# A change to a kernel

A Trainium2 kernel in raw Bass. Each change is traced through the code before it is run; then its result is given, and at the end why.

## The inputs

From the reference program:

~~~python
D_MODEL = 1024
BATCH = 1
SEQ = 256
DEPTH = 2
N_A = DEPTH // 2
N_B = DEPTH - N_A
N_DENSE = (DEPTH + 1) // 2
N_MOE = DEPTH // 2
GLA_HEADS = 4
GLA_DK = D_MODEL // 2 // GLA_HEADS
GLA_DV = D_MODEL // GLA_HEADS
GLA_QK = GLA_HEADS * GLA_DK
GLA_V = GLA_HEADS * GLA_DV
GLA_GATE_RANK = 16
GLA_GATE_NORM = 16.0
GLA_CHUNK = 64
GLA_IN = 2 * GLA_QK + GLA_V + GLA_GATE_RANK + GLA_V
SB_HEADS = 8
SB_HEAD_DIM = D_MODEL // SB_HEADS
SB_BLOCK = 128
FFN_DIM = 2816
N_EXPERTS = 8
TOP_K = 2
EXPERT_DIM = 3584
RMS_EPS = 1e-6
CTX_LEN = 256
GRID_W = 64
N_EVEN = (DEPTH + 1) // 2
N_ODD = DEPTH // 2
A_GROUPS = 4
A_GROUP_DIM = 128
A_WIDTH = A_GROUPS * A_GROUP_DIM
A_CHUNK = 128
B_HEADS = 4
B_HEAD_DIM = 128
B_WIDTH = B_HEADS * B_HEAD_DIM
B_CONV = 3
GDN_CHUNK = 64
AB_SPLITS = (A_WIDTH, 2 * A_WIDTH, 2 * A_WIDTH + 3 * B_WIDTH, 2 * A_WIDTH + 4 * B_WIDTH,
             2 * A_WIDTH + 4 * B_WIDTH + 2 * B_HEADS)
AB_IN = 2 * A_WIDTH + 4 * B_WIDTH + 4 * B_HEADS
C_HEADS = 8
def setup_inputs(seed=0):
    out = dict(first_inputs(seed))
    for name, value in second_inputs(seed + 1).items():
        if name != "x":
            out[name + "_2"] = value
    return out
def setup_inputs(seed=0):
    import zlib
    import numpy as np
    out = dict(_drawn_inputs(seed))
    spreads = {}
    factors = {'ada_b_2': 2.747,
     'norm1_g_2': 4.412,
     'norm2_g_2': 3.21,
     'a_ln_g_2': 8.0,
     'a_ln_b_2': 24.552,
     'b_norm_g_2': 8.0,
     'mla_q_norm_g_2': 8.0,
     'mla_kv_norm_g_2': 8.0,
     'final_g_2': 8.034}
    for name, (base, spread) in spreads.items():
        noise = np.random.default_rng([zlib.crc32(name.encode()), seed]).standard_normal(out[name].shape)
        drawn = base * np.exp(spread * noise) if base else spread * noise
        out[name] = __import__('jax').numpy.asarray(drawn.astype(out[name].dtype))
    for name, factor in factors.items():
        out[name] = (out[name] * factor).astype(out[name].dtype)
    return out
~~~

## The kernel

This version passes the check below. Parts that the changes do not touch are left out, as marked.

~~~python
from contextlib import ExitStack
import numpy as np
import concourse.bass as bass
from concourse import mybir
F32 = mybir.dt.float32
U32 = mybir.dt.uint32
ALU = mybir.AluOpType
ACT = mybir.ActivationFunctionType
AXX = mybir.AxisListType.X
P = 128
D = 1024
KT = D // P
SEQ = 256
TT = SEQ // P
TILE = 2048
RING = 7
# ... lines 17 to 19 left out
EXPERTS = 8
F_MOE = 3584 // P
TILES = 547
F_FFN = 2816 // P
FF = 2816
EPS = 1e-6
CAP = P
GH = 4
MH = 8
BANKS_PLAIN = [0, 1, 2, 3, 0, 1, 2]
BANKS_CONV = [0, 1, 2, 0, 1, 2, 1]
def since(pattern, s):
    n = len(pattern)
    return next(d for d in range(1, n + 1) if pattern[(s - d) % n] == pattern[s])
class Done:
    def __init__(self, sem, chain):
        self.sem, self.n, self.chain = sem, 0, chain
# ... lines 37 to 41 left out
def build(nc, stream, params, where, out):
    order = []
    n_tiles = stream.shape[0]
    width = params.shape[1]
    with ExitStack() as ctx:
# ... lines 47 to 50 left out
        ring = sb("ring", [P, RING, TILE])
        par = sb("par", [P, width])
        h = sb("h", [P, TT, D])
        cx = sb("cx", [P, TT, D])
        hT = sb("hT", [P, KT, 2 * SEQ])
        ARENA = 19968
        arena = sb("arena", [P, ARENA])
        ada = sb("ada", [P, 2, 48, 2])
        small = sb("small", [P, 512])
        ps = ctx.enter_context(nc.psum_tensor("ps", [P, 8, 512], F32))
# ... lines 61 to 66 left out
        tile_used = Done(sem("tile_used"), chain)
        pe_done = Done(sem("pe_done"), chain)
        act_done = Done(sem("act_done"), chain)
        dve_done = Done(sem("dve_done"), chain)
        pool_done = Done(sem("pool_done"), chain)
# ... lines 72 to 86 left out
        def link(eng, done, ins):
            eng.wait_ge(done.sem, done.by(ins))
        def c(name, a=0, b=None):
            off, n = where[name]
            return par[:, off + a:off + (n if b is None else b)]
        cur = [0]
        def reset(at=0):
            cur[0] = at
# ... lines 95 to 104 left out
        ident, ones = c("ident"), c("ones")
        block = ctx.enter_context(nc.Block())
# ... lines 107 to 115 left out
        def load_turns(sp, first, end):
            with sp.Fori(first, end) as turn:
                for s in range(RING):
                    sp.wait_ge(tile_used.sem, turn * RING + (s - RING + 1))
                    sp.dma_start(ring[:, s, :], stream[turn * RING + s]).then_inc(landed[s], 16)
        def weights(pe, kind=None):
# ... lines 122 to 132 left out
        def feature_tile(banks, src, tok0, ntok, kind=None):
# ... lines 134 to 147 left out
        def token_rows(banks, src, tok0, ktiles, cols=512, kper=4, kind=None):
# ... lines 149 to 160 left out
            return tile_used.n
        def inverse_root(pool, out_, in_):
            link(pool, pool_done, nc.gpsimd.tensor_tensor(out_, in_, half_pow[:, 0:in_.shape[1]], ALU.pow))
# ... lines 164 to 195 stand in the diff
                        pe.wait_ge(dve_done.sem, dve_done.n)
                        for j in range(4):
                            last = nc.tensor.transpose(ps[:, b, j * P:j * P + P],
# ... lines 199 to 205 stand in the diff
                        for dst, gain, shift in outs:
                            for j in range(4):
# ... lines 208 to 218 left out
        def copy_bank(b, dst, cols=slice(0, 512)):
            @block.vector
            def _(dve):
                dve.wait_ge(tile_used.sem, tile_used.n)
                dve.wait_ge(pe_done.sem, pe_done.n) if pe_done.n else None
                dve_done.by(nc.vector.tensor_copy(dst, ps[:, b, cols]))
                freed[b] = [(dve_done, dve_done.n)]
        def add_rows(banks, x, half, gate=None, scratch=None):
            @block.vector
            def _(dve):
                dve.wait_ge(tile_used.sem, tile_used.n)
                for n, b in enumerate(banks):
                    xs = x(n)[:, half * 512:half * 512 + 512]
# ... lines 232 to 238 left out
        def settle():
            @block.tensor
            def _(pe):
                after_all(pe)
        half_pow = small[:, 496:512]
        @block.scalar
        def _(act):
            for t in range(TT):
                act.dma_start(h[:, t, :], out["x"][t * P:t * P + P, :]).then_inc(x_in, 16)
        @block.gpsimd
        def _(pool):
            pool_done.by(nc.gpsimd.memset(half_pow, -0.5))
        for eng in (block.tensor, block.scalar, block.vector, block.gpsimd):
            @eng
            def _(e):
                e.wait_ge(params_in, 16)
                e.wait_ge(x_in, 16 * TT)
        @block.scalar
        def _(act):
            link(act, act_done, nc.scalar.activation(c("cond"), c("cond"), ACT.Silu))
# ... lines 259 to 280 left out
                def _(dve):
                    after_all(dve)
                    dve_done.by(nc.vector.tensor_copy(arow[:, n % 2, :], ps[0:2, 7, :]))
                yield
            @block.tensor
            def _(pe):
                after_all(pe)
                spread(pe, 23)
            @block.vector
            def _(dve):
                after_all(dve)
                dve_done.by(nc.vector.tensor_tensor(ada.rearrange("p l n c -> p (l n c)"), ps[:, 6, 0:192],
                                                    c("ada_b"), ALU.add))
# ... lines 294 to 296 left out
            def _(dve):
                after_all(dve)
                link(dve, dve_done, nc.vector.tensor_scalar(small[:, a:b_], small[:, a:b_], 1.0 / n, EPS,
                                                            ALU.mult, ALU.add))
            @block.gpsimd
            def _(pool):
                after_all(pool)
                inverse_root(pool, small[:, a + 16:b_ + 16], small[:, a:b_])
# ... lines 305 to 353 left out
            def _(dve):
                after_all(dve)
                dve_done.by(nc.vector.tensor_copy(glr[0:16, :], ps[0:16, 0, 0:SEQ]))
# ... lines 357 to 375 left out
            def _(dve):
                after_all(dve)
                dve_done.by(nc.vector.scalar_tensor_tensor(la, ps[:, 1:3, :], 0.0, tmp, ALU.min, ALU.subtract))
# ... lines 379 to 407 left out
            def _(act):
                after_all(act)
                link(act, act_done, nc.scalar.activation(expe, expe, ACT.Exp))
                link(act, act_done, nc.scalar.activation(de, bend, ACT.Exp))
            for n in range(2):
                feature_tile([2 + n, 2 + n], hT, 0, SEQ, "gla")
# ... lines 414 to 421 left out
                feature_tile([4 + n, 4 + n], hT, 0, SEQ, "gla")
# ... lines 423 to 438 left out
                feature_tile([b, b], hT, 0, SEQ, "gla")
# ... lines 440 to 526 left out
            def _(e):
                e.wait_ge(rest_in, 16 * (1 + TT))
# ... lines 529 to 578 left out
        def _(dve):
            dve_done.by(nc.vector.memset(small[:, 480:496], 0.0))
            dve.sem_inc(ffn_act, RING)
        reset()
        xs = take(TT, D)
        norm_T(h, [(hT, c("ffn0"), None)], 0, xs)
        reset()
        hid = take(F_FFN, SEQ)
        sg = take(RING, SEQ)
# ... lines 588 to 593 left out
        xs = take(TT, D)
# ... lines 595 to 597 left out
        xs = take(TT, D)
# ... lines 599 to 651 left out
            def _(dve):
                after_all(dve)
                dve_done.by(nc.vector.tensor_tensor(uu, uu, ps[:, b1, :], ALU.add))
            yield
            @block.scalar
            def _(act):
                after_all(act)
                act_done.by(nc.scalar.activation(uu, uu, ACT.Exp))
            yield
            @block.vector
            def _(dve):
                after_all(dve)
                dve_done.by(nc.vector.tensor_tensor(zs, uu, c("sb_mask"), ALU.mult))
# ... lines 665 to 674 left out
            def _(dve):
                after_all(dve)
                dve_done.by(nc.vector.tensor_copy(hT[:, hh, 0:SEQ], ps[:, b0, 0:SEQ]))
# ... lines 678 to 681 left out
        side_by_side([stick_lane(n) for n in range(SB_LANES)])
# ... lines 683 to 688 left out
        moe_silu = sem("moe_silu")
        moe_hid = sem("moe_hid")
        moe_y = sem("moe_y")
        moe_spread = sem("moe_spread")
        moe_place = sem("moe_place")
# ... lines 694 to 702 stand in the diff
        y = take(D)
        tmp = take(P)
        mark = cur[0]
# ... lines 706 to 713 left out
        gates = take(TT, EXPERTS)
# ... lines 715 to 737 left out
        def _(act):
            after_all(act)
            act_done.by(nc.scalar.activation(wsel[:, :, 1], wsel[:, :, 0], ACT.Exp))
# ... lines 741 to 779 left out
        flag_known = dve_done.n
# ... lines 781 to 786 stand in the diff
                                     start=True, stop=False, skip_group_check=True)
            for e in range(EXPERTS):
                for t in range(TT):
                    last = nc.tensor.transpose(ps[:, 4 + e // 2, (e % 2) * SEQ + t * P:(e % 2) * SEQ + t * P + P],
                                               pick[:, t, e, :], ident)
            pe_done.by(last)
# ... lines 793 to 816 stand in the diff
        turns_per = per // RING
        BODY = 2 * RING
        assert per % RING == 0 and nf % BODY == 0
        moe_t0 = tile_used.n
        slot = lambda k: (moe_t0 + k) % RING
        wait_of = lambda k: 16 * ((moe_t0 + k) // RING + 1)
# ... lines 823 to 836 stand in the diff
        def _(pe):
            after_all(pe)
            gather(pe, 0)
            with pe.Fori(0, EXPERTS) as e:
                with pe.Fori(0, nf // BODY) as g:
                    pe.wait_ge(moe_tokens, e + 1)
                    for s in range(BODY):
                        pe.wait_ge(landed[slot(s)], e * (16 * turns_per) + g * (16 * BODY // RING) + wait_of(s))
                        w = ring[:, slot(s), :].rearrange("p (k n) -> p k n", k=KT)
# ... lines 846 to 852 stand in the diff
                pe.wait_ge(moe_hid, e * nf + (nf + 2))
                gather(pe, e + 1)
                for half in range(2):
                    for d in range(kd):
                        k0 = nf + half * kd + d
# ... lines 858 to 864 stand in the diff
                pe.wait_ge(moe_y, e * 2 + 2)
# ... lines 866 to 873 stand in the diff
        def _(act):
            after_all(act)
            with act.Fori(0, EXPERTS) as e:
                with act.Fori(0, nf // BODY) as g:
# ... lines 878 to 888 stand in the diff
            dve.sem_inc(moe_hid, 2)
            dve.wait_ge(moe_gathered, 1)
            copy_tokens(dve)
            with dve.Fori(0, EXPERTS) as e:
                with dve.Fori(0, nf // BODY) as g:
# ... lines 894 to 902 stand in the diff
            pool.sem_inc(moe_spread, 1)
            with pool.Fori(0, EXPERTS) as e:
# ... lines 905 to 909 left out
        def _(dve):
            dve.wait_ge(moe_spread, EXPERTS + 1)
            for t in range(TT):
                ins = nc.vector.tensor_copy(h[:, t, :], ps[:, 2 * t:2 * t + 2, :].rearrange("p b n -> p (b n)"))
            dve.wait_ge(moe_tokens, EXPERTS + 1)
# ... lines 915 to 934 left out
        def _(sp):
            load_turns(sp, 1, moe_turn)
            with sp.If(flag_set(sp)):
# ... lines 938 to 940 left out
                with sp.Fori(0, EXPERTS * per // 2) as i:
                    for s in range(2):
                        sp.wait_ge(over_used, i * 2 + (s + 1))
                        sp.dma_start(oring[:, s, :], stream[i * 2 + (moe_t0 + s)]).then_inc(over_landed[s], 16)
# ... lines 945 to 1007 left out
        def _(dve):
            dve_done.by(nc.vector.tensor_copy(small[:, 480:481], small[:, 481:482]))
# ... lines 1010 to 1025 left out
        def modulation(layer, which, gain, streams=2):
            out_ = []
            @block.vector
            def _(dve):
                after_all(dve)
                for s in range(2):
                    shift = ada[:, layer, 24 * which:24 * which + 8, s]
                    scale = ada[:, layer, 24 * which + 8:24 * which + 16, s]
                    dst = mod[:, s, :]
# ... lines 1035 to 1038 left out
        def gate_rows(layer, which, dst, diag, streams=(0, 1)):
# ... lines 1040 to 1049 left out
                def _(pe):
                    after_all(pe)
                    pe_done.by(nc.tensor.matmul(ps[:, n, :], ones, diag[:, n, :, :].rearrange("p a b -> p (a b)"),
                                                start=True, stop=True))
            for n, (s, q) in enumerate(groups):
                @block.scalar
# ... lines 1056 to 1066 stand in the diff
        vn = take(T4, 512)
        qT, kT = take(GH, 512), take(GH, 512)
        kt, vt = take(T4, GH * P), take(T4, GH * P)
        gT = take(GH, 512)
        settle()
        for n in range(2):
            feature_tile([2 * n, 2 * n + 1], hT, 0, 512)
            for i in range(2):
                @block.scalar
                def _(act):
                    act.wait_ge(tile_used.sem, tile_used.n)
# ... lines 1078 to 1080 left out
        for t in range(T4):
            @block.scalar
            def _(act):
                act.wait_ge(tile_used.sem, tile_used.n)
                act_done.by(nc.scalar.activation(vn[:, t, :], ps[:, 4 + t, :], ACT.Gelu,
                                                 accum_out=small[:, 8 + t:9 + t]))
# ... lines 1087 to 1123 left out
            def _(dve):
                for t in range(T4):
                    last = nc.vector.tensor_tensor(vn[:, t, :], vn[:, t, :], c("ln_b"), ALU.add)
                dve_done.by(last)
# ... lines 1128 to 1131 left out
                def _(pe):
                    after_all(pe)
                feature_tile([6, 7], hT, 0, 512)
                @block.scalar
                def _(act):
                    after_all(act)
                    for i in range(2):
                        act_done.by(nc.scalar.activation(gT[:, 2 * n + i, :], ps[:, 6 + i, :], ACT.Silu))
# ... lines 1140 to 1151 left out
            def _(dve):
                after_all(dve)
                link(dve, dve_done, nc.vector.tensor_copy(abv.rearrange("p t n -> p (t n)"), ps[:, 6, 0:64]))
                dve_done.by(nc.vector.tensor_tensor(lal, abv[:, :, 0:8], bc8(c("dt_bias")), ALU.add))
# ... lines 1156 to 1182 left out
                def _(pe):
                    after_all(pe)
# ... lines 1185 to 1286 left out
        PAIR = 2
# ... lines 1288 to 1290 left out
        both = lambda m: m.unsqueeze(1).to_broadcast([P, PAIR, P])
# ... lines 1292 to 1309 left out
        def _(dve):
            after_all(dve)
            nc.vector.memset(osum, 0.0)
            dve_done.by(nc.vector.tensor_copy(gcs.rearrange("p t n -> p (t n)"), ps[:, 0, 0:32]))
        @block.scalar
        def _(act):
            after_all(act)
            act_done.by(nc.scalar.activation(bgs, gcs, ACT.Exp))
        @block.vector
        def _(dve):
            after_all(dve)
            dve_done.by(nc.vector.tensor_tensor(bgs, bgs, beta, ALU.mult))
# ... lines 1322 to 1333 left out
            def _(dve):
                after_all(dve)
                dve_done.by(nc.vector.memset(S, 0.0))
# ... lines 1337 to 1412 left out
                    def _(act):
                        after_all(act)
                        act_done.by(nc.scalar.activation(lab, ps[:, ba, lo], ACT.Copy))
# ... lines 1416 to 1464 left out
                def _(act):
                    after_all(act)
                    act_done.by(nc.scalar.activation(vnew, ps[:, bb, lo], ACT.Copy))
# ... lines 1468 to 1487 left out
        side_by_side([delta_pair(d, pair) for d in range(2) for pair in range(2)])
# ... lines 1489 to 1498 left out
        def _(dve):
            after_all(dve)
            link(dve, dve_done, nc.vector.tensor_scalar(small[:, 24:40], small[:, 8:24], 1.0 / P, EPS,
                                                        ALU.mult, ALU.add))
        @block.gpsimd
        def _(pool):
            after_all(pool)
            inverse_root(pool, small[:, 8:24], small[:, 24:40])
# ... lines 1507 to 1513 left out
        for hh in range(GH):
# ... lines 1515 to 1521 left out
            def _(dve):
                after_all(dve)
                dve_done.by(nc.vector.scalar_tensor_tensor(yT[:, 4 + hh, :], ps[:, hh, :], c("b_norm"),
                                                           gT[:, hh, :], ALU.mult, ALU.mult))
# ... lines 1526 to 1545 left out
        def _(dve):
            dve.sem_inc(conv_side, 2 * RING)
            dve.sem_inc(conv_hid, RING)
        def conv_feed_forward(layer, ntok):
# ... lines 1550 to 1560 left out
            def _(pe):
                after_all(pe)
                def up(g, s):
# ... lines 1564 to 1571 left out
                    last.then_inc(tile_used.sem, 1)
                turns(pe, nf, looped, up)
            @block.scalar
            def _(act):
                after_all(act)
                def gate(g, s):
                    b = BANKS_CONV[s]
                    act.wait_ge(tile_used.sem, g * RING + (t0 + s + 1))
# ... lines 1580 to 1584 left out
                    nc.scalar.activation(cg[:, b, :], cg[:, b, :], ACT.Silu).then_inc(conv_silu, 1)
# ... lines 1586 to 1613 left out
        def second_ffn(layer, both):
            nonlocal hT
            reset()
# ... lines 1617 to 1633 stand in the diff
        kr2 = take(T4, P)
# ... lines 1635 to 1660 stand in the diff
            x1, x2 = src[:, :, 0:32], src[:, :, 32:64]
            nc.vector.tensor_tensor(a_, x1, cos, ALU.mult)
            link(dve, dve_done, nc.vector.tensor_tensor(b_, x2, sin, ALU.mult))
            link(dve, dve_done, nc.vector.tensor_tensor(dst[:, :, 0:32], a_, b_, ALU.subtract))
# ... lines 1665 to 1775 stand in the diff
            b0, b1 = 2 * lane, 2 * lane + 1
            st = small[:, 64 + 8 * lane:72 + 8 * lane]
            for hh in range(lane, MH, MLA_LANES):
                ro = 64 * (hh % 2)
                for t in range(TT):
# ... lines 1781 to 1787 stand in the diff
                    yield
# ... lines 1789 to 1795 left out
                    def _(act):
                        after_all(act)
                        act_done.by(nc.scalar.activation(pp, ps[:, b0, :], ACT.Exp, bias=st[:, 1:2], scale=scale,
                                                         accum_out=st[:, 2:3]))
# ... lines 1800 to 1828 left out
                def _(dve):
                    after_all(dve)
                    dve_done.by(nc.vector.tensor_copy(oT[:, hh, :], ps[:, b0, 0:SEQ]))
                yield
        side_by_side([latent_lane(n) for n in range(MLA_LANES)])
        @block.vector
        def _(dve):
            after_all(dve)
            dve_done.by(nc.vector.tensor_copy(hT[:, :, 0:SEQ], oT))
# ... lines 1838 to 1840 left out
            def _(e):
                after_all(e)
# ... lines 1843 to 1847 left out
        def _(sp):
            load_turns(sp, moe_turn, n_tiles // RING)
            for t in range(n_tiles // RING * RING, n_tiles):
                sp.wait_ge(tile_used.sem, t - RING + 1)
                sp.dma_start(ring[:, t % RING, :], stream[t]).then_inc(landed[t % RING], 16)
# ... lines 1853 to 1857 left out
def weight_stream(i, order):
    tiles = []
# ... lines 1860 to 1863 left out
    def rows(w, col, cols=512, kper=4):
# ... lines 1865 to 1867 left out
        for k0 in range(0, k, kper):
            t = np.zeros((kper, P, wide), np.float32)
            part = wk[k0:k0 + kper]
# ... lines 1871 to 1880 left out
    of_ada, tiles[:] = list(tiles), []
    w = i["gla_w_in"][0]
    span(w, 0, 1024)
# ... lines 1884 to 1891 stand in the diff
    for f in range(F_FFN):
# ... lines 1893 to 1910 left out
    def conv_ffn(layer):
        for f in range(F_FFN):
            features(i["ffn_w_up_2"][layer], f * P, FF + f * P)
# ... lines 1914 to 1928 stand in the diff
def parameters(i):
# ... lines 1930 to 1981 left out
        before = (j < k) if d == 0 else (j > k)
# ... lines 1983 to 1996 left out
    where, at = {"first": sum(out[name].shape[1] for name in early)}, 0
# ... lines 1998 to 2000 left out
    return np.concatenate(list(out.values()), axis=1).astype(f32), where
def kernel(**inputs):
# ... lines 2003 to 2013 left out
    aps = {n: nc.dram_tensor(n, a, F32, kind="ExternalInput").ap() for n, a in shapes.items()}
    out = nc.dram_tensor("out_0", (SEQ, D), F32, kind="ExternalOutput").ap()
    order = build(nc, aps["in_stream"], aps["in_params"], where,
                  {"x": aps["in_x"], "ctx": aps["in_ctx"], "out": out})
# ... lines 2018 to 2020 left out
~~~

## The check

Each version is built for the chip and then run in the instruction-level simulator with its race detector on. The run must end, and the outputs must be finite and agree with the reference within bounds. A version can fail by a data race, a semaphore race, a deadlock, NaN or inf, wrong values, a read of memory that it has not written, or a refusal by the build. The simulator fills memory that was never written with NaN and refuses most reads of bytes that still belong to an earlier tile. The race detector takes semaphore waits and drains, with what follows from them, as order. Queue order serves between TensorE's matmuls and transposes, except in the row-tile case below; on another engine it does not order a compute instruction's write after an earlier compute instruction's read, whatever the distance. It also counts as data races, when nothing orders them, two engines on one PSUM bank and 32-partition quadrant, reads included; two matmuls from different row tiles of one tiling mode into one bank and quadrant; and two Pool instructions in which different Q7 cores both read or both write the same 16 partitions, the cores being counted from each operand's start partition. A wait on an engine's compute instruction covers its earlier compute instructions. Most reads of SBUF or PSUM bytes last written under another tensor's name are refused, padding included.

## Change 1, to the kernel above

~~~diff
--- before.py
+++ after.py
@@ -164,32 +164,32 @@
         def norm_T(*args):
             for _ in norm_T_steps(*args):
                 pass
-        def norm_T_steps(x, outs, tok0, scratch):
+        def norm_T_steps(x, outs, tok0, scratch, bank0=0, at=0):
             for t in range(TT):
                 @block.scalar
                 def _(act):
                     after_all(act)
                     link(act, act_done, nc.scalar.activation(scratch[:, t, :], x[:, t, :], ACT.Square,
-                                                             accum_out=small[:, t:t + 1]))
+                                                             accum_out=small[:, at + t:at + t + 1]))
             yield
             @block.vector
             def _(dve):
                 dve.wait_ge(act_done.sem, act_done.n)
-                link(dve, dve_done, nc.vector.tensor_scalar(small[:, 2:4], small[:, 0:2], 1.0 / D, EPS,
+                link(dve, dve_done, nc.vector.tensor_scalar(small[:, at + 2:at + 4], small[:, at:at + 2], 1.0 / D, EPS,
                                                             ALU.mult, ALU.add))
             @block.gpsimd
             def _(pool):
                 pool.wait_ge(dve_done.sem, dve_done.n)
-                inverse_root(pool, small[:, 4:6], small[:, 2:4])
+                inverse_root(pool, small[:, at + 4:at + 6], small[:, at + 2:at + 4])
             yield
             for t in range(TT):
                 @block.vector
                 def _(dve):
                     dve.wait_ge(pool_done.sem, pool_done.n)
                     link(dve, dve_done, nc.vector.tensor_scalar(scratch[:, t, :], x[:, t, :],
-                                                                small[:, 4 + t:5 + t], None, ALU.mult))
+                                                                small[:, at + 4 + t:at + 5 + t], None, ALU.mult))
                 for q in range(2):
-                    b = (2 * t + q) % 4
+                    b = bank0 + (2 * t + q) % 4
                     @block.tensor
                     def _(pe):
                         claim(pe, b)
@@ -199,7 +199,7 @@
                                                        scratch[:, t, (4 * q + j) * P:(4 * q + j + 1) * P], ident)
                         pe_done.by(last)
                 for q in range(2):
-                    b = (2 * t + q) % 4
+                    b = bank0 + (2 * t + q) % 4
                     @block.vector
                     def _(dve):
                         dve.wait_ge(pe_done.sem, pe_done.n - 1 + q)
@@ -694,9 +694,9 @@
         reset()
         xn = take(TT, D)
         norm_T(h, [(hT, c("ffn1"), None)], 0, xn)
-        hid = take(F_MOE, P)
-        sg = take(2, P)
-        hTe = take(KT, P)
+        hid = take(F_MOE, CAP)
+        sg = take(2, CAP)
+        hTe = take(KT, CAP)
         pick = take(TT, EXPERTS + 1, P)
         place = take(EXPERTS, SEQ)
         placed = take(SEQ)
@@ -781,6 +781,19 @@
         @block.tensor
         def _(pe):
             after_all(pe)
+            for e in range(EXPERTS):
+                for t in range(TT):
+                    last = nc.tensor.matmul(ps[:, 4, e:e + 1], pick[:, t, e, :], gates[:, t, e:e + 1],
+                                            start=(t == 0), stop=(t == TT - 1))
+            pe_done.by(last)
+        slot_gate = small[:, 280:280 + EXPERTS]
+        @block.vector
+        def _(dve):
+            after_all(dve)
+            dve_done.by(nc.vector.tensor_copy(slot_gate, ps[:, 4, 0:EXPERTS]))
+        @block.tensor
+        def _(pe):
+            after_all(pe)
             for t in range(TT):
                 for half in range(2):
                     nc.tensor.matmul(ps[:, 2 * t + half, :], ident, h[:, t, half * 512:half * 512 + 512],
@@ -793,24 +806,8 @@
         @block.vector
         def _(dve):
             after_all(dve)
-            dve_done.by(nc.vector.tensor_copy(place.rearrange("p e t -> p (e t)"),
-                                              ps[:, 4:8, :].rearrange("p b n -> p (b n)")))
-        for e in range(EXPERTS):
-            @block.vector
-            def _(dve):
-                after_all(dve)
-                nc.vector.tensor_copy(sg[:, 0, :], gates[:, 0, e:e + 1].to_broadcast([P, P]))
-                dve_done.by(nc.vector.tensor_copy(sg[:, 1, :], gates[:, 1, e:e + 1].to_broadcast([P, P])))
-            @block.tensor
-            def _(pe):
-                after_all(pe)
-                for t in range(TT):
-                    last = nc.tensor.matmul(ps[:, 4, t * P:t * P + P], sg[:, t, :], ident, start=True, stop=True)
-                pe_done.by(last)
-            @block.vector
-            def _(dve):
-                after_all(dve)
-                dve_done.by(nc.vector.tensor_tensor(place[:, e, :], place[:, e, :], ps[:, 4, 0:SEQ], ALU.mult))
+            dve_done.by(nc.vector.tensor_tensor(place, ps[:, 4:8, :].rearrange("p b (e t) -> p (b e) t", e=2),
+                                                slot_gate.unsqueeze(2).to_broadcast([P, EXPERTS, SEQ]), ALU.mult))
         nf = F_MOE
         kd = nf // 4
         per = nf + 2 * kd
@@ -823,14 +820,14 @@
         def gather(pe, e):
             for k in range(KT):
                 for t in range(TT):
-                    last = nc.tensor.matmul(ps[:, 4 + k // 4, (k % 4) * P:(k % 4) * P + P],
+                    last = nc.tensor.matmul(ps[:, 4 + k // 4, (k % 4) * P:(k % 4) * P + CAP],
                                             xn[:, t, k * P:k * P + P],
-                                            pick[:, t, bass.ds(e, 1), :].rearrange("p a n -> p (a n)"),
+                                            pick[:, t, bass.ds(e, 1), 0:CAP].rearrange("p a n -> p (a n)"),
                                             start=(t == 0), stop=(t == TT - 1), skip_group_check=True)
             last.then_inc(moe_gathered, 1)
         def copy_tokens(dve):
             for k in range(KT):
-                last = nc.vector.tensor_scalar(hTe[:, k, :], ps[:, 4 + k // 4, (k % 4) * P:(k % 4) * P + P],
+                last = nc.vector.tensor_scalar(hTe[:, k, :], ps[:, 4 + k // 4, (k % 4) * P:(k % 4) * P + CAP],
                                                c("ffn1")[:, k:k + 1], None, ALU.mult)
             last.then_inc(moe_tokens, 1)
         @block.tensor
@@ -846,7 +843,7 @@
                         pe.wait_ge(moe_hid, e * nf + g * BODY + (s + 1))
                         for half in range(2):
                             for k in range(KT):
-                                last = nc.tensor.matmul(ps[:, 4 + s % 2, half * P:half * P + P],
+                                last = nc.tensor.matmul(ps[:, 4 + s % 2, half * P:half * P + CAP],
                                                         w[:, k, half * P:half * P + P], hTe[:, k, :],
                                                         start=(k == 0), stop=(k == KT - 1), skip_group_check=True)
                         last.then_inc(tile_used.sem, 1)
@@ -858,7 +855,7 @@
                         pe.wait_ge(landed[slot(k0)], e * (16 * turns_per) + wait_of(k0))
                         w = ring[:, slot(k0), :].rearrange("p (k n) -> p k n", k=4)
                         for j in range(4):
-                            last = nc.tensor.matmul(ps[:, 6 + half, :], hid[:, 4 * d + j, :], w[:, j, :],
+                            last = nc.tensor.matmul(ps[0:CAP, 6 + half, :], hid[:, 4 * d + j, :], w[:, j, :],
                                                     start=(d == j == 0), stop=(d == kd - 1 and j == 3),
                                                     skip_group_check=True)
                         last.then_inc(tile_used.sem, 1)
@@ -866,8 +863,8 @@
                 pe.wait_ge(moe_place, e + 1)
                 for half in range(2):
                     for t in range(TT):
-                        last = nc.tensor.matmul(ps[:, 2 * t + half, :], placed[:, t * P:t * P + P],
-                                                y[:, half * 512:half * 512 + 512], start=False, stop=False,
+                        last = nc.tensor.matmul(ps[:, 2 * t + half, :], placed[0:CAP, t * P:t * P + P],
+                                                y[0:CAP, half * 512:half * 512 + 512], start=False, stop=False,
                                                 skip_group_check=True)
                 last.then_inc(moe_spread, 1)
         @block.scalar
@@ -878,11 +875,7 @@
                     for s in range(BODY):
                         act.wait_ge(tile_used.sem, e * per + g * BODY + (moe_t0 + s + 1))
                         act.wait_ge(moe_hid, e * nf + g * BODY + (s + 1))
-                        nc.scalar.activation(sg[:, s % 2, :], ps[:, 4 + s % 2, 0:P], ACT.Silu).then_inc(moe_silu, 1)
-                for half in range(2):
-                    act.wait_ge(tile_used.sem, e * per + (moe_t0 + nf + (half + 1) * kd))
-                    nc.scalar.activation(y[:, half * 512:half * 512 + 512], ps[:, 6 + half, :],
-                                         ACT.Copy).then_inc(moe_y, 1)
+                        nc.scalar.activation(sg[:, s % 2, :], ps[:, 4 + s % 2, 0:CAP], ACT.Silu).then_inc(moe_silu, 1)
         @block.vector
         def _(dve):
             after_all(dve)
@@ -894,9 +887,13 @@
                     for s in range(BODY):
                         dve.wait_ge(moe_silu, e * nf + g * BODY + (s + 1))
                         nc.vector.tensor_tensor(hid[:, g * BODY + s, :], sg[:, s % 2, :],
-                                                ps[:, 4 + s % 2, P:2 * P], ALU.mult).then_inc(moe_hid, 1)
+                                                ps[:, 4 + s % 2, P:P + CAP], ALU.mult).then_inc(moe_hid, 1)
                 dve.wait_ge(moe_gathered, e + 2)
                 copy_tokens(dve)
+                for half in range(2):
+                    dve.wait_ge(tile_used.sem, e * per + (moe_t0 + nf + (half + 1) * kd))
+                    nc.vector.tensor_copy(y[0:CAP, half * 512:half * 512 + 512],
+                                          ps[0:CAP, 6 + half, :]).then_inc(moe_y, 1)
         @block.gpsimd
         def _(pool):
             after_all(pool)
@@ -1056,11 +1053,12 @@
                 def _(act):
                     after_all(act) if n == 0 else None
                     act_done.by(nc.scalar.activation(dst[:, s, q * 512:q * 512 + 512], ps[:, n, :], ACT.Copy))
-        reset()
-        xs = take(TT, D)
+        def norm_both(context, latent):
+            reset()
+            side_by_side([norm_T_steps(cx, [(hT, *context)], 0, take(TT, D)),
+                          norm_T_steps(h, [(hT, *latent)], SEQ, take(TT, D), 4, 440)])
         (sc_l, sh_l), (sc_c, sh_c) = modulation(0, 0, c("norm1_0"))
-        norm_T(cx, [(hT, sc_c, sh_c)], 0, xs)
-        norm_T(h, [(hT, sc_l, sh_l)], SEQ, xs)
+        norm_both((sc_c, sh_c), (sc_l, sh_l))
         reset()
         T4 = 4
         uT = take(4, 512)
@@ -1617,17 +1615,15 @@
             xs = take(TT, D)
             (sc_l, sh_l), (sc_c, sh_c) = modulation(layer, 1, c(f"norm2_{layer}"))
             if both:
-                norm_T(cx, [(hT, sc_c, sh_c)], 0, xs)
-            norm_T(h, [(hT, sc_l, sh_l)], SEQ if both else 0, xs)
+                norm_both((sc_c, sh_c), (sc_l, sh_l))
+            else:
+                norm_T(h, [(hT, sc_l, sh_l)], 0, xs)
             reset()
             hid = conv_feed_forward(layer, 512 if both else 256)
             gated_out(layer, 1, hid, 4 if both else 2, F_FFN)
         second_ffn(0, True)
-        reset()
-        xs = take(TT, D)
         (sc_l, sh_l), (sc_c, sh_c) = modulation(1, 0, c("norm1_1"))
-        norm_T(cx, [(hT, sc_c, sh_c)], 0, xs)
-        norm_T(h, [(hT, sc_l, sh_l)], SEQ, xs)
+        norm_both((sc_c, sh_c), (sc_l, sh_l))
         reset()
         zkv = take(T4, 320)
         zq = take(TT, 384)
@@ -1635,26 +1631,16 @@
         ckvT = take(2, 512)
         krT = take(512)
         cqT = take(3, SEQ)
-        settle()
-        token_rows([0, 1, 2, 3], hT, 0, KT, cols=320)
-        for t in range(T4):
-            copy_bank(t, zkv[:, t, :], slice(0, 320))
-        token_rows([4, 5], hT, SEQ, KT, cols=384)
-        for t in range(TT):
-            copy_bank(4 + t, zq[:, t, :], slice(0, 384))
-        mark = cur[0]
-        sq = take(384)
-        @block.scalar
-        def _(act):
-            after_all(act)
-            for t in range(T4):
-                link(act, act_done, nc.scalar.activation(sq[:, 0:256], zkv[:, t, 0:256], ACT.Square,
-                                                         accum_out=small[:, 8 + t:9 + t]))
-            for t in range(TT):
-                link(act, act_done, nc.scalar.activation(sq, zq[:, t, :], ACT.Square,
-                                                         accum_out=small[:, 12 + t:13 + t]))
-        rstd_of((8, 12), 256)
-        rstd_of((12, 14), 384)
+        qnT = take(MH, SEQ)
+        qr = take(TT, 512)
+        qrT = take(4, SEQ)
+        ra, rb = take(8, 32), take(8, 32)
+        v = take(T4, D)
+        MLA_LANES = 4
+        lane_pp = [take(512) for _ in range(MLA_LANES)]
+        lane_pT = [take(T4, SEQ) for _ in range(MLA_LANES)]
+        knT = [hT[:, n, :] for n in range(MH)]
+        oT = qnT
         def rotate(dve, dst, src, t, n, a_, b_):
             cos = c("cos", 32 * t, 32 * t + 32).unsqueeze(1).to_broadcast([P, n, 32])
             sin = c("sin", 32 * t, 32 * t + 32).unsqueeze(1).to_broadcast([P, n, 32])
@@ -1665,111 +1651,172 @@
             nc.vector.tensor_tensor(a_, x2, cos, ALU.mult)
             link(dve, dve_done, nc.vector.tensor_tensor(b_, x1, sin, ALU.mult))
             link(dve, dve_done, nc.vector.tensor_tensor(dst[:, :, 32:64], a_, b_, ALU.add))
-        ra, rb = take(8, 32), take(8, 32)
-        @block.vector
-        def _(dve):
-            after_all(dve)
-            for t in range(T4):
-                link(dve, dve_done, nc.vector.tensor_scalar(zkv[:, t, 0:256], zkv[:, t, 0:256],
-                                                            small[:, 24 + t:25 + t], None, ALU.mult))
-                kr = zkv[:, t, 256:320].unsqueeze(1)
-                if t < 2:
-                    link(dve, dve_done, nc.vector.tensor_copy(kr2[:, t, 0:64], zkv[:, t, 256:320]))
-                else:
-                    rotate(dve, kr2[:, t, 0:64].unsqueeze(1), kr, t - 2, 1, ra[:, 0:1, :], rb[:, 0:1, :])
-                link(dve, dve_done, nc.vector.tensor_copy(kr2[:, t, 64:128], kr2[:, t, 0:64]))
-            for t in range(TT):
-                link(dve, dve_done, nc.vector.tensor_scalar(zq[:, t, :], zq[:, t, :],
-                                                            small[:, 28 + t:29 + t], None, ALU.mult))
-        @block.tensor
-        def _(pe):
-            after_all(pe)
-            for t in range(T4):
+        def key_lane():
+            sq = lane_pp[0]
+            ka, kb = (lane_pp[2][:, a:a + 32].unsqueeze(1) for a in (0, 32))
+            @block.tensor
+            def _(pe):
+                after_all(pe)
+            token_rows([0, 1, 2, 3], hT, 0, KT, cols=320, kind="keys")
+            @block.vector
+            def _(dve):
+                after_all(dve)
+                for t in range(T4):
+                    dve_done.by(nc.vector.tensor_copy(zkv[:, t, :], ps[:, t, 0:320]))
+            @block.scalar
+            def _(act):
+                after_all(act)
+                for t in range(T4):
+                    link(act, act_done, nc.scalar.activation(sq[:, 0:256], ps[:, t, 0:256], ACT.Square,
+                                                             accum_out=small[:, 8 + t:9 + t]))
+            yield
+            rstd_of((8, 12), 256)
+            yield
+            @block.vector
+            def _(dve):
+                after_all(dve)
+                for t in range(T4):
+                    nc.vector.tensor_scalar(zkv[:, t, 0:256], zkv[:, t, 0:256], small[:, 24 + t:25 + t], None,
+                                            ALU.mult)
+                nc.vector.tensor_copy(kr2[:, 0:2, 0:64], zkv[:, 0:2, 256:320])
+                for t in range(2, T4):
+                    rotate(dve, kr2[:, t, 0:64].unsqueeze(1), zkv[:, t, 256:320].unsqueeze(1), t - 2, 1, ka, kb)
+                dve_done.by(nc.vector.tensor_copy(kr2[:, :, 64:128], kr2[:, :, 0:64]))
+            yield
+            @block.tensor
+            def _(pe):
+                after_all(pe)
+                for t in range(T4):
+                    for k in range(2):
+                        nc.tensor.transpose(ps[:, k, t * P:t * P + P], zkv[:, t, k * P:k * P + P], ident)
+                    last = nc.tensor.transpose(ps[:, 2, t * P:t * P + P], kr2[:, t, :], ident)
+                pe_done.by(last)
+            yield
+            @block.vector
+            def _(dve):
+                after_all(dve)
                 for k in range(2):
-                    nc.tensor.transpose(ps[:, k, t * P:t * P + P], zkv[:, t, k * P:k * P + P], ident)
-                last = nc.tensor.transpose(ps[:, 2, t * P:t * P + P], kr2[:, t, :], ident)
-            for t in range(TT):
+                    nc.vector.tensor_scalar(ckvT[:, k, :], ps[:, k, :], c("kv_n")[:, k:k + 1], None, ALU.mult)
+                dve_done.by(nc.vector.tensor_copy(krT, ps[:, 2, :]))
+            yield
+            for what in range(2):
+                for part in range(2):
+                    @block.tensor
+                    def _(pe):
+                        after_all(pe)
+                        w = (weights(pe, "keys") if part == 0 else ring[:, tile_used.n % RING, :])
+                        w = w.rearrange("p (k n) -> p k n", k=2)
+                        for b in range(4):
+                            i = 4 * part + b
+                            for k in range(2):
+                                if what == 0:
+                                    lhs, rhs = w[:, k, i * P:i * P + P], ckvT[:, k, :]
+                                else:
+                                    t, n = i // 2, i % 2
+                                    lhs, rhs = ckvT[:, k, t * P:t * P + P], w[:, k, n * 512:n * 512 + 512]
+                                last = nc.tensor.matmul(ps[:, b, :], lhs, rhs, start=(k == 0), stop=(k == 1))
+                        (tile_used if part == 1 else pe_done).by(last)
+                    def copy(eng_copy, done, banks):
+                        for b in banks:
+                            i = 4 * part + b
+                            dst = knT[i] if what == 0 else v[:, i // 2, (i % 2) * 512:(i % 2) * 512 + 512]
+                            done.by(eng_copy(dst, ps[:, b, :]))
+                    @block.vector
+                    def _(dve):
+                        after_all(dve)
+                        copy(nc.vector.tensor_copy, dve_done, (0, 1))
+                    @block.scalar
+                    def _(act):
+                        after_all(act)
+                        copy(lambda o, x: nc.scalar.activation(o, x, ACT.Copy), act_done, (2, 3))
+                yield
+        def query_lane():
+            sq = lane_pp[1]
+            @block.tensor
+            def _(pe):
+                after_all(pe)
+            token_rows([4, 5], hT, SEQ, KT, cols=384, kind="queries")
+            @block.vector
+            def _(dve):
+                after_all(dve)
+                for t in range(TT):
+                    dve_done.by(nc.vector.tensor_copy(zq[:, t, :], ps[:, 4 + t, 0:384]))
+            @block.scalar
+            def _(act):
+                after_all(act)
+                for t in range(TT):
+                    link(act, act_done, nc.scalar.activation(sq[:, 0:384], ps[:, 4 + t, 0:384], ACT.Square,
+                                                             accum_out=small[:, 12 + t:13 + t]))
+            yield
+            rstd_of((12, 14), 384)
+            yield
+            @block.vector
+            def _(dve):
+                after_all(dve)
+                for t in range(TT):
+                    last = nc.vector.tensor_scalar(zq[:, t, :], zq[:, t, :], small[:, 28 + t:29 + t], None, ALU.mult)
+                dve_done.by(last)
+            yield
+            @block.tensor
+            def _(pe):
+                after_all(pe)
+                for t in range(TT):
+                    for k in range(3):
+                        last = nc.tensor.transpose(ps[:, 4 + k, t * P:t * P + P], zq[:, t, k * P:k * P + P], ident)
+                pe_done.by(last)
+            yield
+            @block.vector
+            def _(dve):
+                after_all(dve)
                 for k in range(3):
-                    last = nc.tensor.transpose(ps[:, 3 + k, t * P:t * P + P], zq[:, t, k * P:k * P + P], ident)
-            pe_done.by(last)
-        @block.vector
-        def _(dve):
-            after_all(dve)
-            for k in range(2):
-                nc.vector.tensor_scalar(ckvT[:, k, :], ps[:, k, :], c("kv_n")[:, k:k + 1], None, ALU.mult)
-            nc.vector.tensor_copy(krT, ps[:, 2, :])
-            for k in range(3):
-                last = nc.vector.tensor_scalar(cqT[:, k, :], ps[:, 3 + k, 0:SEQ], c("q_n")[:, k:k + 1], None,
-                                               ALU.mult)
-            dve_done.by(last)
-        reset(mark)
-        qnT = take(MH, SEQ)
-        qr = take(TT, 512)
-        qrT = take(4, SEQ)
-        ra, rb = take(8, 32), take(8, 32)
-        knT = hT.rearrange("p k t -> p (k t)").rearrange("p (h t) -> p h t", h=MH)
-        v = take(T4, D)
-        MLA_LANES = 4
-        lane_pp = [take(512) for _ in range(MLA_LANES)]
-        lane_pT = [take(T4, SEQ) for _ in range(MLA_LANES)]
-        oT = qnT
-        settle()
-        for n in range(2):
-            @block.tensor
-            def _(pe):
-                w = weights(pe).rearrange("p (k n) -> p k n", k=4)
-                claim(pe, 6, 7)
-                for i in range(4):
-                    for k in range(3):
-                        last = nc.tensor.matmul(ps[:, 6 + i // 2, (i % 2) * SEQ:(i % 2) * SEQ + SEQ],
-                                                w[:, k, i * P:i * P + P], cqT[:, k, :],
-                                                start=(k == 0), stop=(k == 2))
-                tile_used.by(last)
-            for i in range(2):
-                copy_bank(6 + i, qnT[:, 4 * n + 2 * i:4 * n + 2 * i + 2, :].rearrange("p h t -> p (h t)"))
-        token_rows([0, 1], cqT, 0, 3)
-        @block.vector
-        def _(dve):
-            after_all(dve)
-            for t in range(TT):
-                rotate(dve, qr[:, t, :].rearrange("p (h n) -> p h n", h=8),
-                       ps[:, t, :].rearrange("p (h n) -> p h n", h=8), t, 8, ra, rb)
-        @block.tensor
-        def _(pe):
-            after_all(pe)
-            for k in range(4):
+                    last = nc.vector.tensor_scalar(cqT[:, k, :], ps[:, 4 + k, 0:SEQ], c("q_n")[:, k:k + 1], None,
+                                                   ALU.mult)
+                dve_done.by(last)
+            yield
+            @block.tensor
+            def _(pe):
+                after_all(pe)
+            token_rows([4, 5], cqT, 0, 3, kind="queries")
+            yield
+            @block.vector
+            def _(dve):
+                after_all(dve)
                 for t in range(TT):
-                    last = nc.tensor.transpose(ps[:, 2 + k // 2, (k % 2) * SEQ + t * P:(k % 2) * SEQ + t * P + P],
-                                               qr[:, t, k * P:k * P + P], ident)
-            pe_done.by(last)
-        @block.vector
-        def _(dve):
-            after_all(dve)
-            dve_done.by(nc.vector.tensor_copy(qrT.rearrange("p k t -> p (k t)"), ps[:, 2:4, :]))
-        settle()
-        @block.tensor
-        def _(pe):
-            w = weights(pe).rearrange("p (k n) -> p k n", k=2)
-            for i in range(MH):
-                for k in range(2):
-                    last = nc.tensor.matmul(ps[:, i, :], w[:, k, i * P:i * P + P], ckvT[:, k, :],
-                                            start=(k == 0), stop=(k == 1))
-            tile_used.by(last)
-        for i in range(MH):
-            copy_bank(i, knT[:, i, :])
-        @block.tensor
-        def _(pe):
-            w = weights(pe).rearrange("p (k n) -> p k n", k=2)
-            claim(pe, *range(8))
-            for t in range(T4):
-                for n in range(2):
-                    for k in range(2):
-                        last = nc.tensor.matmul(ps[:, 2 * t + n, :], ckvT[:, k, t * P:t * P + P],
-                                                w[:, k, n * 512:n * 512 + 512], start=(k == 0), stop=(k == 1))
-            tile_used.by(last)
-        for t in range(T4):
+                    rotate(dve, qr[:, t, :].rearrange("p (h n) -> p h n", h=8),
+                           ps[:, 4 + t, :].rearrange("p (h n) -> p h n", h=8), t, 8, ra, rb)
             for n in range(2):
-                copy_bank(2 * t + n, v[:, t, n * 512:n * 512 + 512])
+                @block.tensor
+                def _(pe):
+                    if n:
+                        after_all(pe)
+                    w = weights(pe, "queries").rearrange("p (k n) -> p k n", k=4)
+                    for i in range(4):
+                        for k in range(3):
+                            last = nc.tensor.matmul(ps[:, 6 + i // 2, (i % 2) * SEQ:(i % 2) * SEQ + SEQ],
+                                                    w[:, k, i * P:i * P + P], cqT[:, k, :],
+                                                    start=(k == 0), stop=(k == 2))
+                    tile_used.by(last)
+                @block.scalar
+                def _(act):
+                    after_all(act)
+                    act_done.by(nc.scalar.activation(qnT[:, 4 * n:4 * n + 4, :].rearrange("p h t -> p (h t)"),
+                                                     ps[:, 6:8, :].rearrange("p b n -> p (b n)"), ACT.Copy))
+                yield
+            @block.tensor
+            def _(pe):
+                after_all(pe)
+                for k in range(4):
+                    for t in range(TT):
+                        last = nc.tensor.transpose(ps[:, 4 + k // 2, (k % 2) * SEQ + t * P:(k % 2) * SEQ + t * P + P],
+                                                   qr[:, t, k * P:k * P + P], ident)
+                pe_done.by(last)
+            yield
+            @block.vector
+            def _(dve):
+                after_all(dve)
+                dve_done.by(nc.vector.tensor_copy(qrT.rearrange("p k t -> p (k t)"), ps[:, 4:6, :]))
+            yield
+        side_by_side([key_lane(), query_lane()])
         scale = float(128 + 64) ** -0.5
         def latent_lane(lane):
             pp, pT = lane_pp[lane], lane_pT[lane]
@@ -1781,7 +1828,7 @@
                     @block.tensor
                     def _(pe):
                         after_all(pe)
-                        nc.tensor.matmul(ps[:, b0, :], qnT[:, hh, t * P:t * P + P], knT[:, hh, :],
+                        nc.tensor.matmul(ps[:, b0, :], qnT[:, hh, t * P:t * P + P], knT[hh],
                                          start=True, stop=False)
                         pe_done.by(nc.tensor.matmul(ps[:, b0, :], qrT[ro:ro + 64, hh // 2, t * P:t * P + P],
                                                     krT[ro:ro + 64, :], start=False, stop=True))
@@ -1884,8 +1931,10 @@
     rows(w, 1024), rows(w, 1536)
     span(w, 2064, 3088)
     of_gla, tiles[:] = list(tiles), []
-    turn = {"ada": iter(of_ada), "gla": iter(of_gla)}
-    tiles.extend(next(turn[kind]) for kind in order)
+    def in_turn(**lists):
+        turn = {kind: iter(tiles_) for kind, tiles_ in lists.items()}
+        return [next(turn[kind]) for kind in order if kind in turn]
+    tiles.extend(in_turn(ada=of_ada, gla=of_gla))
     both_halves(i["gla_w_out"][0])
     g, u = i["ffn_w_gate"][0], i["ffn_w_up"][0]
     gu = np.concatenate([g, u], axis=1)
@@ -1914,15 +1963,19 @@
         both_halves(i["ffn_w_down_2"][layer])
     conv_ffn(0)
     w = i["mla_w_in_2"][0]
+    before, tiles[:] = list(tiles), []
     rows(w, 384, 320)
+    ukv = i["mla_w_ukv_2"][0].reshape(256, MH, 256)
+    rows(ukv[:, :, 0:128].reshape(256, D), 0, D, 2)
+    rows(ukv[:, :, 128:256].reshape(256, D), 0, D, 2)
+    keys, tiles[:] = list(tiles), []
     rows(w, 0, 384)
     uq = i["mla_w_uq_2"][0].reshape(384, MH, 192)
     nope = uq[:, :, 0:128].reshape(384, MH * 128)
+    rows(uq[:, :, 128:192].reshape(384, MH * 64), 0)
     rows(nope, 0), rows(nope, 512)
-    rows(uq[:, :, 128:192].reshape(384, MH * 64), 0)
-    ukv = i["mla_w_ukv_2"][0].reshape(256, MH, 256)
-    rows(ukv[:, :, 0:128].reshape(256, D), 0, D, 2)
-    rows(ukv[:, :, 128:256].reshape(256, D), 0, D, 2)
+    queries, tiles[:] = list(tiles), before
+    tiles.extend(in_turn(keys=keys, queries=queries))
     both_halves(i["mla_w_out_2"][0])
     conv_ffn(1)
     return np.stack(tiles)
~~~

### Trace

1. Hunks in order.
   - `norm_T_steps` gains `bank0` and `at`.
   - MoE buffers use `CAP` (= P = 128).
   - `slot_gate` = `small[:, 280:288]` is computed by PE in bank 4; `place` is built by one DVE multiply.
   - The copies into `y` move from ACT to DVE.
   - `norm_both` runs two norms side by side, on banks 0-3 and 4-7, with `small` at 0 and at 440.
   - The MLA front becomes `key_lane` (banks 0-3) and `query_lane` (banks 4-7).
   - `knT` becomes a list of `hT` slices.
   - The host stream gets `in_turn` and new tile lists.

2. `CAP` slices. With CAP = 128, `hTe`, `hid`, `0:CAP` and `P:P + CAP` equal the old ranges. No shape moves.

3. Is `slot_gate` the same factor? The matmul gives out[slot, e] = sum over tokens of pick[token, slot] * gates[token, e]. The old code multiplied place[slot, token] by gate[token]. A pick column has at most one token, so both products agree. An empty slot gives 0 times 0. Each column group opens at t=0 and closes at t=1 before the next e, so clearing the bank's bits harms no open sum.

4. Order around bank 4: the DVE copy has `after_all(dve)`, and the next PE block has `after_all(pe)` before transposing into banks 4 to 7. The final multiply reads `ps[:, 4:8, :].rearrange("p b (e t) -> p (b e) t", e=2)`. Strides 512 and 256 with e=2 merge into one axis of 8. One input is in PSUM and the other in SBUF, which the Trainium skill's PSUM page allows for VectorE. Expert 5 sits in bank 6, columns 256-511, matching `4 + e // 2` and `(e % 2) * SEQ`.

5. Does moving the `y` copies deadlock? DVE at expert e finishes `hid`, waits `moe_gathered` e+2, copies tokens, then waits `tile_used` at e*per+moe_t0+28+7 and +14. PE waits `moe_hid` e*28+30, gathers e+1, runs both down halves without needing DVE, then waits `moe_y` 2e+2.
   - e=0: gathered reaches 2, DVE waits +35 and +42, y reaches 2.
   - e=3: gathered 5, y 8.
   - e=7: gathered 9, y 16.
   No cycle.

6. Hazards of that move. DVE reads bank 6 while PE writes bank 7, which are different banks. The next down pass to bank 6 follows PE's wait on `moe_y`. Writing `y` for e+1 follows a `tile_used` raised by a PE instruction after the spread of e. The next `hid` write follows `moe_silu`, hence a later `tile_used`, hence the down reads of e. PE's next up pass waits `moe_tokens` e+2. Closed on each edge.

7. Does lane B of `norm_both` take banks 4-7 too early? PE's `claim` is partly unseen, but PE also does `pe.wait_ge(dve_done.sem, dve_done.n)`. That DVE tick follows waits on pool and on `act_done`, and ACT began with `after_all(act)`. So every earlier reader of banks 4-7 is ordered. `pe_done.n - 1 + q` is formed right after both PE blocks of the same lane, with no visible yield between.

8. Statistics and scratch: lane A uses small 0:6 and lane B 440:446, with separate 2048-word scratches. `mod` already coexisted with a `take(TT, D)` from offset 0 before it was read, so the first scratch after the inner `reset()` takes nothing from it. Any other owners of 280:288 or 440:446 would lie in left-out lines.

9. MLA space: 1280+768+512+1024+512+768 = 4864; plus 2048, 1024, 1024, 512, 4096, 2048, 4096 = 19712 words, below 19968 by 1024 bytes per partition. The old layout also ended at 19712. `sq` and `ka`/`kb` borrow lane_pp[0], [1] and [2], which the attention lanes use only afterwards.

10. Key lane on DVE. The unlinked scales and `kr2[:, 0:2, 0:64]` touch disjoint bytes. `rotate` on t=2 and 3 links `b_` before reading `a_` and `b_`, and links each dst half. The final `kr2[:, :, 64:128]` copy therefore follows a wait covering all earlier DVE work. ACT's square read of banks 0-3 comes with `after_all(act)` after the DVE copies, so no bank is shared in time.

11. Tile held over two parts: part 0 calls `weights(pe, "keys")` and signals `pe_done`; part 1 uses `ring[:, tile_used.n % RING, :]` and then raises `tile_used`. Can the query lane take a tile in between? The `yield` stands outside the `part` loop, so no. Part 1's `after_all(pe)` covers part 0's copies before overwriting banks 0-3. Part 1 copies b=0..3 as i=4..7; for v, i=7 is t=3, columns 512:1024. Correct.

12. `knT[n]` overwrites `hT[:, n, :]`. Both projections read `hT` in the first round; the first write is in round six, after `after_all`. Safe.

13. Query lane, `if n: after_all(pe)`: for n=0 PE writes banks 6 and 7 while DVE may rotate from 4 and 5. Bank 6's last read was the `cqT` copy in round five; PE's `after_all` in round six covers it, and bank 7's norm read too. For n=1 the wait covers ACT's copy. `qnT` gets heads 4n+i in order. The `qr` transposes into 4 and 5 follow `after_all`, hence the rotations.

14. Host order: keys consume 2 (320 columns), 1, 1; queries consume 2, 1 (rope), 1, 1 (nope). The lists hold exactly these: `rows(w, 384, 320)`, two ukv tiles; `rows(w, 0, 384)`, rope, then two nope tiles. `in_turn` filters kinds, so the first call skips keys and queries. The total is unchanged at nine tiles. The appending of `kind` inside `weights` is left out, but the "gla" kind takes the same path.

15. Weighing: no printed line yields a fault. The riskiest new access is PE's n=0 write into banks 6 and 7 without its own wait, closed by `after_all(pe)` before `token_rows([4, 5], cqT, ...)`. What remains is overlap in unseen parts of `small`. The forecast is a pass.

Verdict before the run: it passes the check (chance of passing: 82 in 100).

### Result

The version passed the check.

## Why change 1 passed

A near version failed with a data race:

~~~text
RaceCondition: Single-core race (core 0)
WRITE(ring) without proper synchronization with prior op READ(ring) which is PE instruction #7714, but this WRITE is only synchronized with PE instructions through #7713. The current op is SDMA packets on HWDGE queue of SP (qSPDynamicHW) engines 0,1,2,3,4,5,6,7,8,9,10,11,12,13,14,15 (#515 on engine 0).
Prior Instruction I-14414 :  PE Matmult wait:S[pool_done]>=16 out=[dt.float32@ps_set:[[4096, 128], [1, 512]]] in=[dt.float32@arena_set+2560:[[19968, 128], [1, 512]], dt.float32@ring_set+512:[[14336, 128], [1, 128]]] start_tensor_calc=True stop_tensor_calc=False tile_size=(128, 128) tile_position=(0, 0) 
[cut]
~~~

From that version to this one:

~~~diff
--- before.py
+++ after.py
@@ -24,5 +24,5 @@
 FF = 2816
 EPS = 1e-6
-CAP = 96
+CAP = P
 GH = 4
 MH = 8
@@ -877,8 +877,4 @@
                         act.wait_ge(moe_hid, e * nf + g * BODY + (s + 1))
                         nc.scalar.activation(sg[:, s % 2, :], ps[:, 4 + s % 2, 0:CAP], ACT.Silu).then_inc(moe_silu, 1)
-                for half in range(2):
-                    act.wait_ge(tile_used.sem, e * per + (moe_t0 + nf + (half + 1) * kd))
-                    nc.scalar.activation(y[0:CAP, half * 512:half * 512 + 512], ps[0:CAP, 6 + half, :],
-                                         ACT.Copy).then_inc(moe_y, 1)
         @block.vector
         def _(dve):
@@ -895,4 +891,8 @@
                 dve.wait_ge(moe_gathered, e + 2)
                 copy_tokens(dve)
+                for half in range(2):
+                    dve.wait_ge(tile_used.sem, e * per + (moe_t0 + nf + (half + 1) * kd))
+                    nc.vector.tensor_copy(y[0:CAP, half * 512:half * 512 + 512],
+                                          ps[0:CAP, 6 + half, :]).then_inc(moe_y, 1)
         @block.gpsimd
         def _(pool):
@@ -1705,7 +1705,6 @@
                     def _(pe):
                         after_all(pe)
-                        if part == 0:
-                            state["w"] = weights(pe, "keys").rearrange("p (k n) -> p k n", k=2)
-                        w = state["w"]
+                        w = (weights(pe, "keys") if part == 0 else ring[:, tile_used.n % RING, :])
+                        w = w.rearrange("p (k n) -> p k n", k=2)
                         for b in range(4):
                             i = 4 * part + b
@@ -1731,5 +1730,5 @@
                         after_all(act)
                         copy(lambda o, x: nc.scalar.activation(o, x, ACT.Copy), act_done, (2, 3))
-                    yield
+                yield
         def query_lane():
             sq = lane_pp[1]
@@ -1818,5 +1817,4 @@
                 dve_done.by(nc.vector.tensor_copy(qrT.rearrange("p k t -> p (k t)"), ps[:, 4:6, :]))
             yield
-        state = {}
         side_by_side([key_lane(), query_lane()])
         scale = float(128 + 64) ** -0.5
~~~

The easiest place to break is the weight tile that `key_lane` holds over two parts. Part 0 reads it and signals only `pe_done`; part 1 reads it again and alone raises `tile_used`. The code's rule is in `load_turns`: SP waits on `tile_used.sem` before it refills a ring slot, so no other tile may raise that count between the parts. Here `yield` stands outside the `part` loop, so both parts are emitted before `query_lane` takes a turn. Part 1 finds the slot as `tile_used.n % RING`, which still points at the held tile.

In the near version `yield` stood inside the loop and `state["w"]` carried the view. In round six the query lane's `token_rows([4, 5], cqT, 0, 3, kind="queries")` came between the parts and raised `tile_used`. SP could then refill the slot before part 1 had read it.

The message fits. The matmul reads `ring_set+512`, slot 0 at column 512, which is `i = 4`, the first of part 1. Its other operand, `arena_set+2560`, is `ckvT` (1280 + 768 + 512 words precede it), and it writes bank 0. The SP write is synchronized only through PE #7713, one short of #7714. That the query projection supplied the early count is likely; the message does not name it.

The `CAP` and `y` differences do not touch this pair.

The trace in hindsight. The forecast was right. Step 11 decided it: it asked whether the query lane can take a tile between the parts and closed that on the `yield` outside the loop, which is the fault the near version shows. The recounts hold: 19712 arena words, nine tiles, and `moe_gathered` 9 and `moe_y` 16 at the last expert. Step 3 assumed how `pick` is built, step 7 leaned on the unseen `claim`, step 8 on unseen owners of `small` and the placing of `mod`, step 14 on the unseen body of `weights`. The pass settles these doubts for the check, not for a chip.

To carry over. When lanes are interleaved by `yield` and share one counted ring, check that no `yield` falls between the first read of a tile and the instruction that raises the count for it.
